# A change to a kernel

A Trainium2 kernel in Tile. Each change is traced through the code before it is run; then its result is given, and at the end why.

## The inputs

From the reference program:

~~~python
D_MODEL = 4096
BATCH = 1
SEQ = 256
DEPTH = 1
CHUNK = 64
LEFT_CHUNKS = 8
BAND = LEFT_CHUNKS + 1
ATT_WIDTH = D_MODEL // 2
CONV_WIDTH = D_MODEL - ATT_WIDTH
N_HEADS = 16
HEAD_DIM = ATT_WIDTH // N_HEADS
MAX_REL = 256
CONV_K = 31
PLE_DIM = 256
EPS = 1e-6
NEG_INF = -1e30
IN_COLS = 4 * ATT_WIDTH + 3 * CONV_WIDTH
kernel_name = "hymba_chunked_attn_conformer_conv_block"
_drawn_inputs = setup_inputs
def setup_inputs(seed: int = 0) -> dict:
    key = jax.random.key(seed)
    ks = jax.random.split(key, 20)
    n = jax.random.normal
    f = jnp.float32
    return {
        "x": n(ks[0], (BATCH, SEQ, D_MODEL), f),
        "p": n(ks[1], (DEPTH, BATCH, SEQ, PLE_DIM), f),
        "norm_in_g": 1.0 + 0.05 * n(ks[2], (DEPTH, D_MODEL), f),
        "w_in": n(ks[3], (DEPTH, D_MODEL, IN_COLS), f) * D_MODEL ** -0.5,
        "rel_table": 0.1 * n(ks[4], (DEPTH, N_HEADS, 2 * MAX_REL + 1), f),
        "w_dw": n(ks[5], (DEPTH, CONV_K, CONV_WIDTH), f) * CONV_K ** -0.5,
        "b_dw": 0.02 * n(ks[6], (DEPTH, CONV_WIDTH), f),
        "conv_ln_g": 1.0 + 0.05 * n(ks[7], (DEPTH, CONV_WIDTH), f),
        "conv_ln_b": 0.02 * n(ks[8], (DEPTH, CONV_WIDTH), f),
        "w_pw": n(ks[9], (DEPTH, CONV_WIDTH, CONV_WIDTH), f) * CONV_WIDTH ** -0.5,
        "b_pw": 0.02 * n(ks[10], (DEPTH, CONV_WIDTH), f),
        "attn_out_g": 1.0 + 0.05 * n(ks[11], (DEPTH, ATT_WIDTH), f),
        "conv_out_g": 1.0 + 0.05 * n(ks[12], (DEPTH, CONV_WIDTH), f),
        "w_out": n(ks[13], (DEPTH, D_MODEL, D_MODEL), f) * D_MODEL ** -0.5,
        "ple_norm_g": 1.0 + 0.05 * n(ks[14], (DEPTH, D_MODEL), f),
        "w_ple_gate": n(ks[15], (DEPTH, D_MODEL, D_MODEL), f) * D_MODEL ** -0.5,
        "b_ple_gate": 0.02 * n(ks[16], (DEPTH, D_MODEL), f),
        "w_ple": n(ks[17], (DEPTH, PLE_DIM, D_MODEL), f) * PLE_DIM ** -0.5,
        "final_g": 1.0 + 0.05 * n(ks[18], (D_MODEL,), f),
    }
def setup_inputs(seed=0):
    import zlib
    import numpy as np
    out = dict(_drawn_inputs(seed))
    spreads = {}
    factors = {'b_dw': 3.814,
     'conv_ln_g': 2.827,
     'conv_ln_b': 8.0,
     'b_pw': 5.087,
     'attn_out_g': 3.434,
     'conv_out_g': 3.451,
     'ple_norm_g': 27.21,
     'b_ple_gate': 64.0}
    for name, (base, spread) in spreads.items():
        noise = np.random.default_rng([zlib.crc32(name.encode()), seed]).standard_normal(out[name].shape)
        drawn = base * np.exp(spread * noise) if base else spread * noise
        out[name] = __import__('jax').numpy.asarray(drawn.astype(out[name].dtype))
    for name, factor in factors.items():
        out[name] = (out[name] * factor).astype(out[name].dtype)
    return out
~~~

## The kernel

This version passes the check below. Parts that the changes do not touch are left out, as marked.

~~~python
from collections import deque
from contextlib import ExitStack, contextmanager
from functools import partial
import concourse.bass as bass
import concourse.tile as tile
from concourse import mybir
from concourse.masks import make_identity
from concourse._compat import with_exitstack
F32 = mybir.dt.float32
F32R = mybir.dt.float32r
AF = mybir.ActivationFunctionType
ALU = mybir.AluOpType
AX = mybir.AxisListType
P = 128
NB = 512
KC = 2
WARM = (5, 3, 2)
EPS = 1e-6
NEG = -1e30
@with_exitstack
def hybrid_block(
    ctx: ExitStack,
# ... lines 23 to 43 left out
):
    nc = tc.nc
    _, T, D = x.shape
    NH = T // P
    AW = attn_out_g.shape[1]
    CW = conv_out_g.shape[1]
    H = rel_table.shape[1]
    HD = AW // H
    TAPS = w_dw.shape[1]
    PAD = TAPS - 1
    PLE = p.shape[3]
    KD = D // P
    KCW = CW // P
    GH = NB // HD
    MAXR = (rel_table.shape[2] - 1) // 2
    assert HD == P and NH == 2
    sides = [tc.nc.default_side, bass.opposite_side(tc.nc.default_side)]
    def pool(name, bufs, stack=ctx, side=0, **kw):
        return stack.enter_context(tc.tile_pool(name=name, bufs=bufs, side=sides[side], **kw))
    cpool = pool("cpool", 1)
    act = pool("act", 8)
    wpool = pool("wpool", 5)
    big = pool("big", 8)
    keep = pool("keep", 1)
    ps_acc = pool("ps_acc", 4, space=bass.MemoryType.PSUM)
    ps_tmp = pool("ps_tmp", 4, space=bass.MemoryType.PSUM)
    first_scratch, first_sums = ExitStack(), ExitStack()
    spool = pool("spool", 2, first_scratch, 1)
    upool = pool("upool", 2, first_sums)
    more = None
    def tmp_psum():
        return ps_tmp.tile([P, 512], F32, tag="tmp", name="tmp_ps")
    pin = tc.keep_in_program_order
    gin_rows = spool.tile([KD, P], F32, tag="s", name="gin_rows")
    nc.sync.dma_start(gin_rows, norm_in_g[0].rearrange("(k q) -> k q", q=P))
    o_q, o_k, o_v, o_za = 0, AW, 2 * AW, 3 * AW
    o_a, o_g, o_zc = 4 * AW, 4 * AW + CW, 4 * AW + 2 * CW
    w_in0 = w_in[0]
    x_first = act.tile([P, NH, NB], F32, tag="act", name="xin")
    def two_columns(w, kb, col, apart):
        rows = w[kb * P : (kb + 1) * P, :]
        return bass.AP(
            tensor=rows.tensor, offset=rows.offset + col,
            ap=[list(rows.ap[0]), [apart, 2], [1, NB]],
        )
    w_first = [wpool.tile([P, 2, NB], F32, tag="w", name="wt") for _ in range(2)]
    for j, col in enumerate((o_a, o_g)):
        nc.scalar.dma_start(w_first[0][:, j], w_in0[:P, col : col + NB])
    for lo, hi in ((0, P), (P, 2 * P), (2 * P, NB)):
        nc.sync.dma_start(
            x_first[:, :, lo:hi], x[0, :, lo:hi].rearrange("(h q) n -> q h n", q=P)
        )
    pin(nc.sync.dma_start(w_first[1], two_columns(w_in0, 1, o_a, o_g - o_a)))
    idle = spool.tile([P, NB], mybir.dt.bfloat16, tag="pT", name="idle")
    nc.vector.memset(idle, 0.0)
    idle_out = cpool.tile([P, 1], F32, name="idle_out")
    pin(nc.scalar.activation(idle_out, idle[:, :1], AF.Sigmoid))
    idle_ps = tmp_psum()
    def warm(n):
        for _ in range(n):
            pin(nc.tensor.matmul(idle_ps, idle[:, :P], idle, start=True, stop=True))
    warm(WARM[0])
    ident = cpool.tile([P, P], F32, name="ident")
    make_identity(nc, ident)
    mean_w = spool.tile([P, P], F32, name="mean_w", bufs=1)
    nc.gpsimd.memset(mean_w, 1.0 / CW)
    mhalf = cpool.tile([P, NH], F32, name="mhalf")
    nc.gpsimd.memset(mhalf, -0.5)
    def rsqrt(dst, src, n):
        nc.vector.tensor_scalar(dst, src, 1.0 / n, EPS, ALU.mult, ALU.add)
        nc.gpsimd.tensor_tensor(dst, dst, mhalf[:, : dst.shape[1]], ALU.pow)
    gin_ps = tmp_psum()
    pin(nc.tensor.transpose(gin_ps[:, :KD], gin_rows, ident[:KD, :KD]))
    warm(WARM[1])
    g_in = cpool.tile([P, KD], F32, name="g_in")
    pin(nc.vector.tensor_copy(g_in, gin_ps[:, :KD]))
    def big_tile(pool=None):
        return (pool or big).tile([P, 4, 2, T], F32R, tag="big", name="big_t")
    def split_from_psum(dst, i, src, scale):
        hi, lo = dst[:, i, 0, :], dst[:, i, 1, :]
        return (
            nc.scalar.activation(hi, src, AF.Identity, scale=scale),
            nc.vector.scalar_tensor_tensor(
                lo, src, scale, hi.bitcast(F32), ALU.mult, ALU.subtract
            ),
        )
    last_transpose = []
    def transposed(src, blocks, then=lambda ins: None):
        pt = tmp_psum()
        for i, b in enumerate(blocks):
            for h in range(NH):
                last_transpose[:] = [
                    nc.tensor.transpose(
                        pt[:, i * T + h * P : i * T + (h + 1) * P],
                        src[:, h, b * P : (b + 1) * P],
                        ident,
                    )
                ]
                then(*last_transpose)
        return [pt[:, i * T : (i + 1) * T] for i in range(len(blocks))]
    later = deque()
    def fill(n):
        with queued_behind(recent[1:]):
            for _ in range(min(n, len(later))):
                later.popleft()()
    def weight_parts(w, col, k0, kc, tiles=None):
        wt = wpool.tile([P, KC, NB], F32, tag="w", name="wt")
        nc.sync.dma_start(
            wt[:, :kc, :],
            w[k0 * P : (k0 + kc) * P, col : col + NB].rearrange("(k q) n -> q k n", q=P),
        )
        return parts_of(wt, kc, tiles)[0]
    def part_tiles():
        return [wpool.tile([P, KC, NB], F32R, tag=tag, name=tag, bufs=3) for tag in ("wh", "wl")]
    def parts_of(wt, kc, tiles=None):
        if tiles is None:
            tiles = part_tiles()
        wh, wl = tiles
        made = (
            nc.scalar.copy(wh[:, :kc, :], wt[:, :kc, :]),
            nc.vector.tensor_tensor(
                wl[:, :kc, :], wt[:, :kc, :], wh[:, :kc, :].bitcast(F32), ALU.subtract
            ),
        )
        recent[:] = made
        return (wh, wl), made
    recent = []
    @contextmanager
    def queued_behind(made):
        with ExitStack() as queued:
            for ins in made:
                queued.enter_context(tc.issue_after(ins.ins))
            yield
    def accumulate(acc, h, lhs, kb, wh, wl, k, kblocks, then=lambda ins: None):
        t, i = lhs[kb // 4], kb % 4
        xh = t[:, i, 0, h * P : (h + 1) * P]
        xl = t[:, i, 1, h * P : (h + 1) * P]
        for kind in range(3):
            a, b = ((xh, wh), (xl, wh), (xh, wl))[kind]
            then(
                nc.tensor.matmul(
                    acc, a, b[:, k, :],
                    start=kb == 0 and kind == 0, stop=kb == kblocks - 1 and kind == 2,
                )
            )
    def product(w, col, lhs, kblocks, pool=None, tag="acc", fills=2):
        acc = [
            (pool or ps_acc).tile([P, NB], F32, tag=tag, name=f"acc{h}") for h in range(NH)
        ]
        for k0 in range(0, kblocks, KC):
            kc = min(KC, kblocks - k0)
            wh, wl = weight_parts(w, col, k0, kc)
            for k in range(kc):
                for h in range(NH):
                    accumulate(acc[h], h, lhs, k0 + k, wh, wl, k, kblocks)
            fill(fills)
        return acc
    def sum_rows():
        return [spool.tile([P, NB], F32, tag="row", name="comb", bufs=3) for _ in range(2)]
    def combined_parts(dst, at, s, a, a01, a11, g, then=lambda ins: None):
        a00, a10 = a[:, :P], a[:, P:]
        s3, s5, s2, s4 = (s[:, i * P : (i + 1) * P] for i in range(4))
# ... lines 206 to 210 left out
        def split():
            hi, lo = dst[:, at : at + 2, 0, :], dst[:, at : at + 2, 1, :]
            src = s.rearrange("q (i t) -> q i t", t=T)
            then(nc.scalar.copy(hi, src))
            then(nc.vector.tensor_tensor(lo, src, hi.bitcast(F32), ALU.subtract))
        return split
    def combine(dst, at, pts, g):
        a, s = sum_rows()
        nc.scalar.activation(a[:, :T], pts[0], AF.Identity, scale=g[:, :1])
        combined_parts(dst, at, s, a[:, :T], pts[1][:, :P], pts[1][:, P:], g[:, 1:2])()
    def combine_again(dst, at, t, i, rows, then=lambda ins: None):
        a, s = rows
        then(
            nc.vector.tensor_tensor(
                a.rearrange("q (i t) -> q i t", t=T), t[:, i : i + 2, 0, :].bitcast(F32),
                t[:, i : i + 2, 1, :].bitcast(F32), ALU.add,
            )
        )
        return combined_parts(dst, at, s, a[:, :T], a[:, T : T + P], a[:, T + P :], 1.0, then)
    def comb_tile(combs, n_kept=0):
        if len(combs) < D // NB // 2 - 1 + n_kept:
            combs.append(big_tile(more))
        else:
            combs.append(keep.tile([P, 4, 2, T], F32R, tag="comb", name="comb_t"))
    def operand(src, g, c, tiles, combs, pool=None, combined=True):
        t = big_tile(pool)
        if c % 2 == 0:
            comb_tile(combs)
        for pair in range(2):
            blocks = (2 * pair, 2 * pair + 1)
            pts = transposed(src, blocks)
            for b, pt in zip(blocks, pts):
                split_from_psum(t, b, pt, g[:, b : b + 1])
            if pair == 0 and combined:
                combine(combs[c // 2], 2 * (c % 2), pts, g[:, :2])
        tiles.append(t)
    def pair_parts(src):
        tiles = [upool.tile([P, 2, NB], F32R, tag=tag, name=tag) for tag in ("uh", "ul")]
        return parts_of(src, 2, tiles)[0]
    def units(text):
        return [(int(u.rstrip("*+")), u[-1] if u[-1] in "*+" else "") for u in text.split()]
    dense = units("1 0* 3 2* 5 4* 6* 7 8* 9 10* 11 12* 14* 13 15")
    first = units("0 1 3 5 7 9 11 13 15 2* 8 4* 10 6* 12 14")
    early = units("1 3 5 0+ 7 9 2+ 11 13 4+ 15 8 6+ 10 12 14")
    early_six = units("1 3 5 7 0* 9 2* 11 4* 13 6* 15 8* 10* 12 14")
    early_fills = (5, 6, 1, 5, 6, 1, 5, 6, 1, 5, 6, 1, 2, 5, 5, 4)
# ... lines 257 to 260 left out
        w, col, lhs, comb, order, on_helpers, ahead=None, fills=(0,), on_begin=None, apart=NB,
        left=(), begin=None,
    ):
        c = [[ps_acc.tile([P, NB], F32, tag="acc", name=f"acc{h}{j}") for j in range(2)] for h in range(NH)]
# ... lines 265 to 267 left out
        for n, (_, seven) in enumerate(order[: len(order) - n_left]):
# ... lines 269 to 271 left out
        made, held = [], []
# ... lines 273 to 286 left out
        def add(name, x, w2, n, final, kinds=range(3), then=lambda ins: None):
            for kind in kinds:
                a, b = ((x[0], w2[0]), (x[1], w2[0]), (x[0], w2[1]))[kind]
                made.append(
                    nc.tensor.matmul(
                        banks[name], a, b, start=name not in begun,
                        stop=final and ends[name] == n and kind == 2 and not (left and name in "P2 P3 P4"),
                    )
                )
                begun.add(name)
                then(made[-1])
        def block(kb, h):
            t = lhs[kb // 4]
            return [t[:, kb % 4, q, h * P : (h + 1) * P] for q in range(2)]
        def add_plain(n, k, wh, wl, **kw):
            pair = order[n][0]
            for j in range(2):
                for h in range(NH):
                    name = (("P2", "P3"), ("P4", "X"))[h][j]
                    add(name, block(2 * pair + k, h), (wh[:, j], wl[:, j]), n, k == 1, **kw)
        sums = {}
        def sums_ahead(n):
            for m in range(n, min(n + 3, len(order))):
                if order[m][1] != "+" or m in sums:
                    continue
                ua = sums[m] = upool.tile([P, 2, NB], F32, tag="u", name="ua")
                rows = w[2 * order[m][0] * P : (2 * order[m][0] + 1) * P, :]
                step = P * rows.ap[0][0]
                def columns(first, step):
                    return bass.AP(
                        tensor=rows.tensor, offset=rows.offset + first,
                        ap=[list(rows.ap[0]), [step, 2], [1, NB]],
                    )
                nc.sync.dma_start(ua, columns(col + apart, 0))
                nc.gpsimd.dma_start(ua, columns(col, step + apart), accum_op=ALU.add)
        done, after = 0, ExitStack()
        if begin:
            done, behind = begin(add_plain)
            for ins in behind:
                after.enter_context(tc.issue_after(ins.ins))
        last_seven = max((n for n, (_, seven) in enumerate(order) if seven), default=None)
        for n, (pair, seven) in enumerate(order):
            if n < done:
# ... lines 330 to 333 left out
            for k in range(2):
                wt = wpool.tile([P, 2, NB], F32, tag="w", name="wt")
                if seven == "+" and k == 0:
                    nc.sync.dma_start(wt[:, 0], w[2 * pair * P : (2 * pair + 1) * P, col : col + NB])
                else:
                    nc.sync.dma_start(wt, two_columns(w, 2 * pair + k, col, apart))
                wts.append(wt)
            sums_ahead(n)
            if n >= len(order) - n_left:
                for k in range(2):
                    tiles = left[2 * (n - len(order) + n_left) + k]
                    held.append((2 * pair + k, parts_of(wts[k], 2, tiles and tiles())[0]))
                fill(fills[n % len(fills)])
                continue
            if not seven:
                for k in range(2):
                    add_plain(n, k, *parts_of(wts[k], 2)[0])
                fill(fills[n % len(fills)])
                continue
            begins = not helper
            if begins:
                for name in ("P1", "P5", "P7", "P6"):
                    helper[name] = ps_tmp.tile([P, NB], F32, tag="tmp", name=f"acc_{name}")
# ... lines 357 to 363 left out
            else:
                ua = upool.tile([P, 2, NB], F32, tag="u", name="ua")
# ... lines 366 to 370 left out
            if seven != "+":
                ub = upool.tile([P, 2, NB], F32, tag="u", name="ub")
# ... lines 373 to 375 left out
            recent[:] = latest
            first = len(made)
            def s_of(i):
                t, at = comb[pair] if isinstance(comb, dict) else (comb[pair // 4], pair % 4)
                return [t[:, at + i // 2, q, (i % 2) * P : (i % 2 + 1) * P] for q in range(2)]
            k0, k1 = 2 * pair, 2 * pair + 1
# ... lines 382 to 390 left out
            if begins:
                tc.add_manual_dep(
                    made[first].ins, last_transpose[0].ins.name,
                    mybir.DependencyInfo(mybir.DependencyClass.NoSync, mybir.DependencyReason.DATA),
                    reason="transposes before the helpers take their banks",
                )
            if n == last_seven:
                on_helpers(helper)
            fill(fills[n % len(fills)])
        after.close()
        return (c, add_left) if left else c
    tt, stt = nc.vector.tensor_tensor, nc.vector.scalar_tensor_tensor
    QUARTERS = ((0, 0), (1, 0), (0, 1), (1, 1))
    def helper_sums(helper, z):
        nc.scalar.copy(z[1][0], helper["P1"])
        tt(z[1][0], helper["P6"], z[1][0], ALU.add)
        tt(z[0][1], helper["P5"], z[1][0], ALU.add)
        tt(z[1][0], helper["P7"], z[1][0], ALU.add)
        tt(z[1][1], helper["P5"], z[1][0], ALU.add)
    def sum_tiles():
        t = [spool.tile([P, NH, NB], F32, tag="stage", name="z") for _ in range(2)]
        return t, [[t[j][:, h] for j in range(2)] for h in range(NH)]
    def scaled_pair(w, col, apart, order, r, fills, **kw):
        t, z = [], []
        def on_helpers(helper):
            for dst, src in zip((t, z), sum_tiles()):
                dst.extend(src)
            nc.scalar.activation(z[0][0], helper["P1"], AF.Identity, scale=r[:, :1])
            helper_sums(helper, z)
            for h, j in QUARTERS[1:]:
                nc.scalar.activation(z[h][j], z[h][j], AF.Identity, scale=r[:, h : h + 1])
        c = mixed_product(w, col, xT, xS, order, on_helpers, fills=fills, apart=apart, **kw)
        for h, j in QUARTERS:
            stt(
                z[h][j], c[h][j], r[:, h : h + 1], z[h][j],
                ALU.mult, ALU.subtract if j else ALU.add,
            )
        return t
    def square_sum(dst, src, scale=1.0):
        junk = spool.tile([P, NB], mybir.dt.bfloat16, tag="junk", name="junk", bufs=1)
        return nc.scalar.activation(junk[:, : src.shape[1]], src, AF.Square, scale=scale, accum_out=dst)
    def rstd_of(partial, n, name):
        r = cpool.tile([P, partial.shape[1]], F32, name=name)
        nc.vector.tensor_reduce(r, partial, AX.X, ALU.add)
        rsqrt(r, r, n)
        return r
    ssq_x = cpool.tile([P, NH, D // NB], F32, name="ssq_x")
    xT = []
    xS = {}
    for c in range(0, 4, 2):
        if c:
            t = upool.tile([P, 4, 2, T], F32R, tag="big", name="big_t", bufs=1)
        else:
            t = keep.tile([P, 4, 2, T], F32R, tag="comb", name="comb_t")
        xS.update({2 * c: (t, 0), 2 * c + 2: (t, 2)})
    r_x = cpool.tile([P, NH], F32, name="r_x")
    def combinations(c, then=lambda ins: None):
        rest = []
        def begin():
            rows = spool.tile([P, 2, NB], F32, tag="stage", name="comb")
            rest.append(
                combine_again(*xS[2 * c], xT[c], 0, (rows[:, 0], rows[:, 1]), then)
            )
        return begin, lambda: rest.pop()()
    def first_pairs(add):
        xin, weights, made = [x_first], [w_first], {}
        n_x = D // NB
        def load(n):
            weights.append([])
            for k in range(2):
                t = wpool.tile([P, 2, NB], F32, tag="w", name="wt")
                pin(nc.sync.dma_start(t, two_columns(w_in0, 2 * first[n][0] + k, o_a, o_g - o_a)))
                weights[n].append(t)
            if n < n_x:
                t = act.tile([P, NH, NB], F32, tag="act", name="xin")
                src = x[0, :, n * NB : (n + 1) * NB].rearrange("(h q) n -> q h n", q=P)
                pin(nc.sync.dma_start(t, src))
                xin.append(t)
        def parts(n, k):
            made[n, k], both = parts_of(weights[n][k], 2)
            for ins in both:
                pin(ins)
        def high(k, cols=slice(0, 2)):
            pin(nc.vector.tensor_copy(made[0, k][0][:, cols], w_first[k][:, cols]))
        def low(k):
            wh, wl = made[0, k]
            pin(nc.vector.tensor_tensor(wl, w_first[k], wh.bitcast(F32), ALU.subtract))
        def operands(c, *banks):
            pts = [zip(blocks, transposed(xin[c], blocks, then=pin)) for blocks in banks]
            for b, pt in (one for turn in zip(*pts) for one in turn):
                both = split_from_psum(xT[c], b, pt, g_in[:, 4 * c + b : 4 * c + b + 1])
                last[:] = [*(pin(i) for i in both), *last_transpose]
        def products(n, k, *kinds):
            for kind in kinds or (range(3),):
                add(n, k, *made[n, k], kinds=kind, then=pin)
        last = []
        sums = deque(part for c in range(1, 4) for part in combinations(c, pin))
        xT.append(big_tile())
        load(1)
        for k in range(2):
# ... lines 491 to 506 left out
        for n in range(1, n_x + 1):
# ... lines 508 to 511 left out
            for h in range(NH):
                pin(square_sum(ssq_x[:, h, n - 1 : n], xin[n - 1][:, h, :]))
            if n >= 3:
                for dst, src in parameter_loads[2 * (n - 3) : 2 * (n - 2)]:
                    pin(nc.scalar.dma_start(dst, src))
            if n == n_x:
                parameters(pin)
# ... lines 519 to 521 left out
            if n < n_x:
                xT.append(big_tile())
                operands(n, (0, 1), (2, 3))
                parts(n + 1, 1)
            if n == n_x - 1:
                behind[:] = last
            products(n, 1, *split)
        nc.vector.tensor_reduce(r_x, ssq_x, AX.X, ALU.add)
        rsqrt(r_x, r_x, D)
        later.extend(combinations(0))
        return n_x + 1, behind
    rows = [(conv_ln_g, KCW), (conv_ln_b, KCW), (b_dw, KCW), (attn_out_g, AW // P),
            (conv_out_g, KCW), (ple_norm_g, KD)]
    n_rows = sum(n for _, n in rows)
    at = [sum(n for _, n in rows[:i]) for i in range(len(rows))]
    prm_rows = spool.tile([n_rows, P], F32, tag="s", name="prm_rows")
    DWC = 4
    DWR = TAPS * KCW // DWC
    dw_rows = spool.tile([DWR, DWC, P], F32, tag="hd", name="dw_rows", bufs=5)
    taps = w_dw[0].rearrange("t (b j q) -> (t b) j q", j=DWC, q=P)
    parameter_loads = [
        (prm_rows[r0 : r0 + n, :], src[0].rearrange("(k q) -> k q", q=P))
        for (src, n), r0 in zip(rows, at)
    ] + [
        (dw_rows[lo:hi], taps[lo:hi])
        for lo, hi in ((0, DWR // 32 * 32), (DWR // 32 * 32, DWR))
    ]
    prm = cpool.tile([P, n_rows], F32, name="prm")
    ln_g, ln_b, bdw, ga, gc, gp = (prm[:, a : a + n] for a, (_, n) in zip(at, rows))
    dw = spool.tile([P, KCW, TAPS], F32, name="dw", bufs=1)
    def parameters(then):
# ... lines 553 to 570 left out
    def conv_tap(cv, uT, i, b, k):
        if k == PAD:
            nc.vector.tensor_scalar(
                cv[:, i, :], uT[:, i, :], dw[:, b, k : k + 1], bdw[:, b : b + 1], ALU.mult, ALU.add
            )
        else:
            nc.vector.scalar_tensor_tensor(
                cv[:, i, PAD - k :], uT[:, i, : T + k - PAD], dw[:, b, k : k + 1],
                cv[:, i, PAD - k :], ALU.mult, ALU.add,
            )
    def more_combinations(pair):
        if pair in (7, 9):
            c = (pair + 1) // 2
            xS[2 * c] = act.tile([P, 2, 2, T], F32R, tag="act", name="comb_x"), 0
            later.extendleft(reversed(combinations(c)))
    def glu_conv(c):
        if c == 0:
            sg, gate = scaled_pair(
                w_in0, o_a, o_g - o_a, first, r_x, (1,), begin=first_pairs
            )
        else:
            last = c == CW // NB - 1
            sg, gate = scaled_pair(
                w_in0, o_a + c * NB, o_g - o_a, *((early_six, r_x, six_fills) if last else (early, r_x, early_fills)),
                ahead=more_combinations if last else None,
            )
        for h in range(NH):
            nc.scalar.activation(gate[:, h, :], gate[:, h, :], AF.Sigmoid)
            tt(sg[:, h, :], sg[:, h, :], gate[:, h, :], ALU.mult)
        uT = spool.tile([P, 4, T], F32, tag="hd", name="uT", bufs=5)
        for pair in range(2):
            pt = tmp_psum()
            for i in range(2):
                for h in range(NH):
                    b = 2 * pair + i
                    nc.tensor.transpose(
                        pt[:, i * T + h * P : i * T + (h + 1) * P],
                        sg[:, h, b * P : (b + 1) * P],
                        ident,
                    )
            nc.scalar.copy(
                uT[:, 2 * pair : 2 * pair + 2, :], pt.rearrange("q (i t) -> q i t", t=T)
            )
        cv = act.tile([P, 4, T], F32, tag="act", name="cv")
        for i in range(4):
            for k in reversed(range(TAPS)):
                later.append(partial(conv_tap, cv, uT, i, 4 * c + i, k))
        conv.append(cv)
    uS = []
    def layer_norm_swish():
        add = nc.vector.tensor_tensor
        st = {}
        def hd_tile(name):
            return spool.tile([P, 4, T], F32, tag="hd", name=name, bufs=5)
        def fold(s):
            add(s[:, :2, :], s[:, :2, :], s[:, 2:, :], ALU.add)
            add(s[:, 0, :], s[:, 0, :], s[:, 1, :], ALU.add)
            return s[:, 0, :]
        def stat(key, m, scale=1.0):
            st[key] = cpool.tile([P, T], F32, tag="ln_stat", name=key)
            nc.scalar.activation(st[key], m, AF.Identity, scale=scale)
        def mean(s):
            m = tmp_psum()
            nc.tensor.matmul(m[:, :T], mean_w, fold(s), start=True, stop=True)
            stat("mu", m[:, :T])
        def total(c):
            if c == 0:
                st["s"] = hd_tile("lnsum")
                add(st["s"], conv[0], conv[1], ALU.add)
            elif c > 1:
                add(st["s"], st["s"], conv[c], ALU.add)
        def center(c, i):
            cv = conv[c]
            nc.vector.tensor_tensor(cv[:, i, :], cv[:, i, :], st["mu"], ALU.subtract)
        def square(c):
            s = hd_tile("sq")
            nc.scalar.activation(s, conv[c], AF.Square)
            if c == 0:
                st["q"] = s
            else:
                add(st["q"], st["q"], s, ALU.add)
        def variance(s):
            s = fold(s)
            m = tmp_psum()
            for h in range(NH):
                nc.tensor.matmul(
                    m[:, h : h + 1], s[:, h * P : (h + 1) * P], mean_w[:, :1],
                    start=True, stop=True,
                )
            st["r"] = cpool.tile([P, NH], F32, name="r_ln")
            rsqrt(st["r"], m[:, :NH], 1)
        def spread(s):
            m = tmp_psum()
            for h in range(NH):
                d = s[:, 0, h * P : (h + 1) * P]
                nc.vector.tensor_scalar(d, ident, st["r"][:, h : h + 1], None, ALU.mult)
                nc.tensor.matmul(m[:, h * P : (h + 1) * P], mean_w, d, start=True, stop=True)
            stat("rs", m[:, :T], float(CW))
        def swish(c, i):
            cv, b = conv[c], 4 * c + i
            nc.vector.tensor_tensor(cv[:, i, :], cv[:, i, :], st["rs"], ALU.mult)
            nc.scalar.activation(
                cv[:, i, :], cv[:, i, :], AF.Silu,
                scale=ln_g[:, b : b + 1], bias=ln_b[:, b : b + 1],
            )
        def split(c, i):
            if i == 0:
                assert more is not None
                uS.append(big_tile(more))
            hi, lo = uS[c][:, i, 0, :], uS[c][:, i, 1, :]
            nc.scalar.copy(hi, conv[c][:, i, :])
            nc.vector.tensor_tensor(lo, conv[c][:, i, :], hi.bitcast(F32), ALU.subtract)
        n = len(conv)
        rest = [lambda: None] * 4
        later.extend(partial(total, c) for c in range(n))
        later.append(lambda: mean(st["s"]))
        later.extend(rest)
        for c in range(n):
            later.extend(partial(center, c, i) for i in range(4))
            later.append(partial(square, c))
        later.append(lambda: variance(st["q"]))
        later.extend(rest)
        later.append(lambda: spread(st["s"]))
        later.extend(rest)
        for c in range(n):
            later.extend(partial(swish, c, i) for i in range(4))
        for c in range(n):
            later.extend(partial(split, c, i) for i in range(4))
    y_a = []
    ssq_a = cpool.tile([P, NH, AW // NB], F32, name="ssq_a")
    def to_heads(st, name):
        t = spool.tile([P, GH, T], F32, tag="hd", name=name, bufs=5)
        for pair in range(GH // 2):
            pt = tmp_psum()
            for i in range(2):
                for h in range(NH):
                    b = 2 * pair + i
                    nc.tensor.transpose(
                        pt[:, i * T + h * P : i * T + (h + 1) * P],
                        st[:, h, b * P : (b + 1) * P],
                        ident,
                    )
            nc.scalar.copy(
                t[:, 2 * pair : 2 * pair + 2, :], pt.rearrange("q (i t) -> q i t", t=T)
            )
        return t
    def attention(g, qT, kT, v, bias):
        y = act.tile([P, NH, NB], F32, tag="act", name="y_a")
        for hd in range(GH):
            sp = tmp_psum()
            nc.tensor.matmul(sp[:, :P], qT[:, hd, :P], kT[:, hd, :P], start=True, stop=True)
            nc.tensor.matmul(sp[:, P : P + T], qT[:, hd, P:], kT[:, hd, :], start=True, stop=True)
            s = spool.tile([P, P + T], F32, tag="s", name="s")
            nm = spool.tile([P, NH], F32, tag="nm", name="nm")
            den = spool.tile([P, NH], F32, tag="den", name="den")
            for h, (lo, hi) in enumerate(((0, P), (P, P + T))):
                n = hi - lo
                nc.vector.scalar_tensor_tensor(
                    s[:, lo:hi], sp[:, lo:hi], HD ** -0.5, bias[:, hd, n - 1 :: -1],
                    ALU.mult, ALU.add,
                )
                nc.vector.tensor_reduce(nm[:, h : h + 1], s[:, lo:hi], AX.X, ALU.max, negate=True)
                nc.scalar.activation(
                    s[:, lo:hi], s[:, lo:hi], AF.Exp, bias=nm[:, h : h + 1],
                    accum_out=den[:, h : h + 1],
                )
            nc.vector.reciprocal(den, den)
            pt = tmp_psum()
            for j in range(3):
                nc.tensor.transpose(pt[:, j * P : (j + 1) * P], s[:, j * P : (j + 1) * P], ident)
            pT = spool.tile([P, 3 * P], F32, tag="pT", name="pT")
            nc.scalar.copy(pT, pt[:, : 3 * P])
            o = tmp_psum()
            vc = slice(hd * HD, (hd + 1) * HD)
            nc.tensor.matmul(o[:, :HD], pT[:, :P], v[:, 0, vc], start=True, stop=True)
            nc.tensor.matmul(o[:, HD : 2 * HD], pT[:, P : 2 * P], v[:, 0, vc], start=True, stop=False)
            nc.tensor.matmul(o[:, HD : 2 * HD], pT[:, 2 * P :], v[:, 1, vc], start=False, stop=True)
            for h in range(NH):
                nc.scalar.activation(
                    y[:, h, vc], o[:, h * HD : (h + 1) * HD], AF.Identity, scale=den[:, h : h + 1]
                )
        for h in range(NH):
            square_sum(ssq_a[:, h, g : g + 1], y[:, h, :])
        y_a.append(y)
    def heads(g):
        nonlocal more
        bias = spool.tile([P, GH, T], F32, tag="hd", name="bias", bufs=5)
        span = 2 * MAXR + 1
        nc.sync.dma_start(
            bias,
            bass.AP(
                tensor=rel_table.tensor,
                offset=rel_table.offset + g * GH * span + MAXR + P - (T - 1),
                ap=[[1, P], [span, GH], [1, T]],
            ),
        )
        nc.gpsimd.memset(bias[: P // 2, :, : P // 2], NEG)
        q, k = scaled_pair(w_in0, o_q + g * NB, o_k - o_q, early, r_x, (4,) if g == n_g - 1 else early_fills)
        qT, kT = to_heads(q, "qT"), to_heads(k, "kT")
        if g == n_g - 1:
            first_sums.close()
            more = pool("more", 4)
        accv = product(w_in0, o_v + g * NB, xT, KD)
        v = spool.tile([P, NH, NB], F32, tag="hd", name="v", bufs=5)
        for h in range(NH):
            nc.scalar.activation(v[:, h, :], accv[h], AF.Identity, scale=r_x[:, h : h + 1])
        attention(g, qT, kT, v, bias)
    n_g = H // GH
    assert n_g == CW // NB
    glu_conv(0)
    for g in range(n_g):
        if g + 1 < n_g:
            glu_conv(g + 1)
        else:
            layer_norm_swish()
        heads(g)
    r_a = rstd_of(ssq_a, AW, "r_a")
    def broadcast_row(src, n0, n, **kw):
        kw = kw or dict(tag="row", bufs=3)
        t = spool.tile([P, n], F32, name="row", **kw)
        nc.sync.dma_start(
            t, bass.AP(tensor=src.tensor, offset=src.offset + n0, ap=[[0, P], [1, n]])
        )
        return t
    fill(len(later))
    point = units("1 3 4 5 0* 6 2* 7"), units("0 1 2 3 4 5 6 7")
    uC = {}
    for c in range(2):
        uC[2 * c] = act.tile([P, 2, 2, T], F32R, tag="act", name="comb_u"), 0
        scratch = spool.tile([P, 2, NB], F32, tag="stage", name="comb")
        combine_again(*uC[2 * c], uS[c], 0, (scratch[:, 0], scratch[:, 1]))()
    first_scratch.close()
    spool = upool = pool("lpool", 2, side=1)
    y_c = []
    ssq_c = cpool.tile([P, NH, CW // NB], F32, name="ssq_c")
    for c0, order in zip(range(0, CW // NB, 2), point):
        row = broadcast_row(b_pw, c0 * NB, 2 * NB, tag="stage")
        rows = [row[:, j * NB : (j + 1) * NB] for j in range(2)]
        ys, z = [], []
        def y_tiles():
            ys.extend(act.tile([P, NH, NB], F32, tag="act", name="y_c") for _ in range(2))
        def on_helpers(helper):
            y_tiles()
            z.extend([ys[j][:, h, :] for j in range(2)] for h in range(NH))
            tt(z[0][0], helper["P1"], rows[0], ALU.add)
            helper_sums(helper, z)
            for h, j in QUARTERS[1:]:
                tt(z[h][j], z[h][j], rows[j], ALU.subtract if j else ALU.add)
        acc = mixed_product(w_pw[0], c0 * NB, uS, uC, order, on_helpers)
        if not z:
            y_tiles()
        for h, j in QUARTERS:
            y = ys[j][:, h, :]
            if z:
                tt(y, acc[h][j], y, ALU.subtract if j else ALU.add)
            else:
                tt(y, acc[h][j], rows[j], ALU.add)
            square_sum(ssq_c[:, h, c0 + j : c0 + j + 1], y)
        y_c.extend(ys)
    nc.scalar.activation(idle_out, ssq_c[:, 0, 1:2], AF.Silu)
    r_c = rstd_of(ssq_c, CW, "r_c")
    xS = [xS[0][0]]
    for c in range(2, D // NB):
        if c % 2 == 0:
            comb_tile(xS, 1)
        combine_again(xS[c // 2], 2 * (c % 2), xT[c], 0, sum_rows())()
    def gated(ys, c0, col, r_y, order, ahead):
        _, z = sum_tiles()
        def on_helpers(helper):
            nc.scalar.copy(z[0][0], helper["P1"])
            helper_sums(helper, z)
        acc = mixed_product(w_in0, col + c0 * NB, xT, xS, order, on_helpers, ahead=ahead, fills=(2,))
        for h, j in QUARTERS:
            zz, y = z[h][j], ys[c0 + j][:, h, :]
            tt(zz, acc[h][j], zz, ALU.subtract if j else ALU.add)
            nc.scalar.activation(zz, zz, AF.Silu, scale=r_x[:, h : h + 1])
            later.append(partial(stt, y, y, r_y[:, h : h + 1], zz, ALU.mult, ALU.mult))
    def before_last(make):
        return lambda pair: make(0) if pair == dense[-1][0] else None
    yT, yS = [], []
    def y_ahead(pair):
        while len(yT) < min(pair // 2 + 2, D // NB):
            c = len(yT)
            if c == D // NB - 2:
                fill(len(later))
            y, g, at = (y_a[c], ga, 4 * c) if c < len(y_a) else (y_c[c - len(y_a)], gc, 4 * (c - len(y_a)))
            operand(
                y, g[:, at : at + 4], c, yT, yS, None if c else more, combined=c < D // NB - 1
            )
        if pair == late[9][0]:
            rest = []
            later.append(
                lambda: rest.append(combine_again(yS[-1], 2, yT[-1], 0, sum_rows()))
            )
            later.append(lambda: rest.pop()())
    for ys, o_z, r_y in ((y_a, o_za, r_a), (y_c, o_zc, r_c)):
        for c0 in range(0, len(ys), 2):
            last = ys is y_c and c0 + 2 == len(ys)
            gated(
                ys, c0, o_z, r_y, dense,
                before_last(y_ahead) if last else None,
            )
    hs, hT, hS = [], [], []
    pT = []
    def embedding():
        pin = spool.tile([P, NH, PLE], F32, tag="row", name="pin", bufs=3)
        nc.sync.dma_start(pin, p[0, 0].rearrange("(h q) n -> q h n", q=P))
        pT.append(big_tile(more))
        for b, pt in enumerate(transposed(pin, range(PLE // P))):
            split_from_psum(pT[0], b, pt, 1.0)
    def h_ahead(pair):
        while len(hT) < min(pair // 2 + 2, D // NB):
            c = len(hT)
            operand(hs[c], gp[:, 4 * c : 4 * c + 4], c, hT, hS)
            if len(hT) == D // NB:
                embedding()
    ssq_h = cpool.tile([P, NH, D // NB], F32, name="ssq_h")
    for c0 in range(0, D // NB, 2):
        for j in range(2):
            hc = act.tile([P, NH, NB], F32, tag="act", name="hc")
# ... lines 891 to 895 left out
        def on_helpers(helper):
            _, z = sum_tiles()
            h00, h01, h10, h11 = (hs[c0 + j][:, h, :] for h in range(NH) for j in range(2))
            tt(h00, helper["P1"], h00, ALU.add)
            helper_sums(helper, z)
            tt(h01, h01, z[0][1], ALU.subtract)
            tt(h10, h10, z[1][0], ALU.add)
            tt(h11, h11, z[1][1], ALU.subtract)
        acc = mixed_product(
            w_out[0], c0 * NB, yT, yS, dense if c0 else late, on_helpers,
            ahead=y_ahead if c0 == 0 else before_last(h_ahead) if c0 + 2 == D // NB else None,
            fills=(2,),
        )
        for h, j in QUARTERS:
            hc = hs[c0 + j][:, h, :]
            tt(hc, acc[h][j], hc, ALU.add)
            later.append(partial(square_sum, ssq_h[:, h, c0 + j : c0 + j + 1], hc))
    fill(len(later))
    r_h = rstd_of(ssq_h, D, "r_h")
    n_f = D // NB
    ssq_f = cpool.tile([P, NH, n_f + 2], F32, name="ssq_f")
    nc.vector.memset(ssq_f[:, :, :1], EPS)
    square_f = partial(square_sum, scale=D ** -0.5)
    def gated_pair(c0, order, ahead):
        _, z = sum_tiles()
        rows, fgs = [], []
        def on_begin():
            rows.extend(broadcast_row(b_ple_gate, (c0 + j) * NB, NB) for j in range(2))
        def on_helpers(helper):
            stt(z[0][0], helper["P1"], r_h[:, :1], rows[0], ALU.mult, ALU.add)
            helper_sums(helper, z)
            for h, j in QUARTERS[1:]:
                zz = z[h][j]
                stt(
                    zz, zz, r_h[:, h : h + 1], rows[j],
                    ALU.mult, ALU.subtract if j else ALU.add,
                )
            fgs.extend(broadcast_row(final_g, (c0 + j) * NB, NB) for j in range(2))
        acc = mixed_product(
            w_ple_gate[0], c0 * NB, hT, hS, order, on_helpers, ahead=ahead, fills=(4,),
            on_begin=on_begin,
        )
        pacc = [
            product(w_ple[0], (c0 + j) * NB, pT, PLE // P, pool=ps_tmp, tag="tmp", fills=0)
            for j in range(2)
        ]
# ... lines 942 to 951 left out
    for c0 in range(0, n_f - 2, 2):
        gated_pair(c0, dense if c0 else late, None if c0 else h_ahead)
    c0 = n_f - 2
    _, z = sum_tiles()
    def kept():
        t = big_tile(more).rearrange("q a b t -> q (a b t)")
        return [
            t[:, i * 2 * NB : (i + 1) * 2 * NB].rearrange("q (j n) -> q j n", n=NB)
            for i in range(2)
        ]
    rows, fgs = [], []
    def on_begin():
        rows.extend(broadcast_row(b_ple_gate, (c0 + j) * NB, NB) for j in range(2))
    def scaled(h, j):
        zz = z[h][j]
        return stt(zz, zz, r_h[:, h : h + 1], rows[j], ALU.mult, ALU.subtract if j else ALU.add)
    def on_helpers(helper):
        stt(z[0][0], helper["P1"], r_h[:, :1], rows[0], ALU.mult, ALU.add)
        helper_sums(helper, z)
        fgs.extend(broadcast_row(final_g, (c0 + j) * NB, NB) for j in range(2))
    acc, add_left = mixed_product(
        w_ple_gate[0], c0 * NB, hT, hS, final, on_helpers, fills=(4,), on_begin=on_begin,
        left=[None] * 3 + [kept] * 3,
    )
    fill(len(later))
    w_p = []
    for j in range(2):
        wt = wpool.tile([P, 2, NB], F32, tag="w", name="wt")
# ... lines 980 to 983 left out
    def embedded(h, j):
        pacc = ps_tmp.tile([P, NB], F32, tag="tmp", name="pacc")
        for k in range(PLE // P):
            accumulate(pacc, h, pT, k, *w_p[j], k, PLE // P, then=pin)
        return pacc
    def gate(h, j, a, op, cols=slice(0, NB)):
        gt = z[h][j][:, cols]
        pin(stt(gt, a, r_h[:, h : h + 1], gt, ALU.mult, op))
        pin(nc.scalar.activation(gt, gt, AF.Sigmoid))
    def add_gated(h, j, pacc, at, cols=slice(0, NB)):
        gt, hc = z[h][j][:, cols], hs[c0 + j][:, h, cols]
        pin(tt(gt, pacc[:, cols], gt, ALU.mult))
        pin(tt(hc, hc, gt, ALU.add))
        return partial(square_f, ssq_f[:, h, at : at + 1], hc)
    def weigh(h, j):
        pin(tt(z[h][j], hs[c0 + j][:, h, :], fgs[j], ALU.mult))
    end = cpool.tile([P, 2, NH], F32, name="end")
    def sum_of(h, at):
        s = end[:, 0, h : h + 1]
        pin(nc.vector.tensor_reduce(s, ssq_f[:, h, :at], AX.X, ALU.add))
        return s
    def rstd_with(h, s, at):
        r = end[:, 1, h : h + 1]
        pin(tt(r, ssq_f[:, h, at : at + 1], s, ALU.add))
        nc.gpsimd.tensor_tensor(r, r, mhalf[:, :1], ALU.pow)
        return r
    def store(h, r, blocks=range(n_f)):
        for c in blocks:
            t = hs[c][:, h, :] if c < c0 else z[h][c - c0]
            if c % 2:
                pin(nc.scalar.activation(t, t, AF.Identity, scale=r))
            else:
                pin(nc.vector.tensor_scalar(t, t, r, None, ALU.mult))
            nc.sync.dma_start(out[0, h * P : (h + 1) * P, c * NB : (c + 1) * NB], t)
# ... lines 1018 to 1036 left out
    for i, cols in enumerate(halves):
        part = ps_acc.tile([P, NB], F32, tag="acc", name="part")
# ... lines 1039 to 1051 left out
_INS = ['x', 'p', 'norm_in_g', 'w_in', 'rel_table', 'w_dw', 'b_dw', 'conv_ln_g', 'conv_ln_b',
        'w_pw', 'b_pw', 'attn_out_g', 'conv_out_g', 'w_out', 'ple_norm_g', 'w_ple_gate',
        'b_ple_gate', 'w_ple', 'final_g']
_OUTS = [((1, 256, 4096), 'float32')]
def kernel(**inputs):
# ... lines 1057 to 1063 left out
    for name in _INS:
        a = _np.ascontiguousarray(inputs[name])
        arrays[f"in_{name}_dram"] = a
        args.append(nc.dram_tensor(f"in_{name}_dram", a.shape, _mybir.dt.from_np(a.dtype), kind="ExternalInput").ap())
    for i, (shape, dtype) in enumerate(_OUTS):
        dt = _mybir.dt.from_np(_np.dtype(dtype))
        args.append(nc.dram_tensor(f"out_{i}_dram", shape, dt, kind="ExternalOutput").ap())
# ... lines 1071 to 1076 left out
~~~

## The check

Each version is built for the chip and then run in the instruction-level simulator with its race detector on. The run must end, and the outputs must be finite and agree with the reference within bounds. A version can fail by a data race, a semaphore race, a deadlock, NaN or inf, wrong values, a read of memory that it has not written, or a refusal by the build. The simulator fills memory that was never written with NaN and refuses most reads of bytes that still belong to an earlier tile. Tile gives a tile its slot at its first write; tiles of one tag take their slots in the order in which the code first writes them, while other ready work may be reordered; a deadlock over slots is found when the kernel is built.

## Change 1, to the kernel above

~~~diff
--- before.py
+++ after.py
@@ -135,7 +135,7 @@
                 last_transpose[:] = [
                     nc.tensor.transpose(
                         pt[:, i * T + h * P : i * T + (h + 1) * P],
-                        src[:, h, b * P : (b + 1) * P],
+                        src[:, h, b] if len(src.shape) == 4 else src[:, h, b * P : (b + 1) * P],
                         ident,
                     )
                 ]
@@ -407,13 +407,14 @@
         tt(z[0][1], helper["P5"], z[1][0], ALU.add)
         tt(z[1][0], helper["P7"], z[1][0], ALU.add)
         tt(z[1][1], helper["P5"], z[1][0], ALU.add)
-    def sum_tiles():
-        t = [spool.tile([P, NH, NB], F32, tag="stage", name="z") for _ in range(2)]
+    def sum_tiles(**kw):
+        kw = kw or dict(tag="stage")
+        t = [spool.tile([P, NH, NB], F32, name="z", **kw) for _ in range(2)]
         return t, [[t[j][:, h] for j in range(2)] for h in range(NH)]
-    def scaled_pair(w, col, apart, order, r, fills, **kw):
+    def scaled_pair(w, col, apart, order, r, fills, home={}, **kw):
         t, z = [], []
         def on_helpers(helper):
-            for dst, src in zip((t, z), sum_tiles()):
+            for dst, src in zip((t, z), sum_tiles(**home)):
                 dst.extend(src)
             nc.scalar.activation(z[0][0], helper["P1"], AF.Identity, scale=r[:, :1])
             helper_sums(helper, z)
@@ -428,7 +429,8 @@
         return t
     def square_sum(dst, src, scale=1.0):
         junk = spool.tile([P, NB], mybir.dt.bfloat16, tag="junk", name="junk", bufs=1)
-        return nc.scalar.activation(junk[:, : src.shape[1]], src, AF.Square, scale=scale, accum_out=dst)
+        to = junk.rearrange("q (g d) -> q g d", d=src.shape[2]) if len(src.shape) == 3 else junk[:, : src.shape[1]]
+        return nc.scalar.activation(to, src, AF.Square, scale=scale, accum_out=dst)
     def rstd_of(partial, n, name):
         r = cpool.tile([P, partial.shape[1]], F32, name=name)
         nc.vector.tensor_reduce(r, partial, AX.X, ALU.add)
@@ -620,8 +622,6 @@
     def layer_norm_swish():
         add = nc.vector.tensor_tensor
         st = {}
-        def hd_tile(name):
-            return spool.tile([P, 4, T], F32, tag="hd", name=name, bufs=5)
         def fold(s):
             add(s[:, :2, :], s[:, :2, :], s[:, 2:, :], ALU.add)
             add(s[:, 0, :], s[:, 0, :], s[:, 1, :], ALU.add)
@@ -698,8 +698,7 @@
             later.extend(partial(split, c, i) for i in range(4))
     y_a = []
     ssq_a = cpool.tile([P, NH, AW // NB], F32, name="ssq_a")
-    def to_heads(st, name):
-        t = spool.tile([P, GH, T], F32, tag="hd", name=name, bufs=5)
+    def to_heads(st, t):
         for pair in range(GH // 2):
             pt = tmp_psum()
             for i in range(2):
@@ -714,8 +713,9 @@
                 t[:, 2 * pair : 2 * pair + 2, :], pt.rearrange("q (i t) -> q i t", t=T)
             )
         return t
-    def attention(g, qT, kT, v, bias):
-        y = act.tile([P, NH, NB], F32, tag="act", name="y_a")
+    def attention(g):
+        qT, kT, v, bias = qs[g], ks.pop(g), vs.pop(g), biases.pop(g)
+        y = qT.rearrange("q g (h d) -> q h g d", h=NH)
         for hd in range(GH):
             sp = tmp_psum()
             nc.tensor.matmul(sp[:, :P], qT[:, hd, :P], kT[:, hd, :P], start=True, stop=True)
@@ -747,14 +747,16 @@
             nc.tensor.matmul(o[:, HD : 2 * HD], pT[:, 2 * P :], v[:, 1, vc], start=False, stop=True)
             for h in range(NH):
                 nc.scalar.activation(
-                    y[:, h, vc], o[:, h * HD : (h + 1) * HD], AF.Identity, scale=den[:, h : h + 1]
+                    y[:, h, hd], o[:, h * HD : (h + 1) * HD], AF.Identity, scale=den[:, h : h + 1]
                 )
         for h in range(NH):
-            square_sum(ssq_a[:, h, g : g + 1], y[:, h, :])
+            square_sum(ssq_a[:, h, g : g + 1], y[:, h])
         y_a.append(y)
-    def heads(g):
-        nonlocal more
-        bias = spool.tile([P, GH, T], F32, tag="hd", name="bias", bufs=5)
+    qs, ks, vs, biases = {}, {}, {}, {}
+    def hd_tile(name):
+        return spool.tile([P, GH, T], F32, tag="hd", name=name, bufs=5)
+    def load_bias(g):
+        bias = biases[g] = hd_tile("bias")
         span = 2 * MAXR + 1
         nc.sync.dma_start(
             bias,
@@ -765,25 +767,43 @@
             ),
         )
         nc.gpsimd.memset(bias[: P // 2, :, : P // 2], NEG)
-        q, k = scaled_pair(w_in0, o_q + g * NB, o_k - o_q, early, r_x, (4,) if g == n_g - 1 else early_fills)
-        qT, kT = to_heads(q, "qT"), to_heads(k, "kT")
-        if g == n_g - 1:
-            first_sums.close()
-            more = pool("more", 4)
+    def keys(g, fills):
+        q, k = scaled_pair(w_in0, o_q + g * NB, o_k - o_q, early, r_x, fills)
+        qs[g] = act.tile([P, GH, T], F32, tag="act", name="qT")
+        to_heads(q, qs[g])
+        ks[g] = hd_tile("kT")
+        to_heads(k, ks[g])
+    def paired_values(g, order, fills, **kw):
+        vs[g], vs[g + 1] = scaled_pair(w_in0, o_v + g * NB, NB, order, r_x, fills, **kw)
+    def single_values(g):
         accv = product(w_in0, o_v + g * NB, xT, KD)
-        v = spool.tile([P, NH, NB], F32, tag="hd", name="v", bufs=5)
+        vs[g] = spool.tile([P, NH, NB], F32, tag="hd", name="v", bufs=5)
         for h in range(NH):
-            nc.scalar.activation(v[:, h, :], accv[h], AF.Identity, scale=r_x[:, h : h + 1])
-        attention(g, qT, kT, v, bias)
+            nc.scalar.activation(vs[g][:, h, :], accv[h], AF.Identity, scale=r_x[:, h : h + 1])
     n_g = H // GH
-    assert n_g == CW // NB
+    assert n_g == CW // NB == 4
     glu_conv(0)
-    for g in range(n_g):
-        if g + 1 < n_g:
-            glu_conv(g + 1)
-        else:
-            layer_norm_swish()
-        heads(g)
+    glu_conv(1)
+    load_bias(0)
+    keys(0, early_fills)
+    paired_values(0, early, early_fills, home=dict(tag="hd", bufs=5))
+    attention(0)
+    glu_conv(2)
+    load_bias(1)
+    keys(1, early_fills)
+    attention(1)
+    glu_conv(3)
+    load_bias(2)
+    keys(2, early_fills)
+    single_values(2)
+    attention(2)
+    layer_norm_swish()
+    load_bias(3)
+    keys(3, (4,))
+    first_sums.close()
+    more = pool("more", 4)
+    single_values(3)
+    attention(3)
     r_a = rstd_of(ssq_a, AW, "r_a")
     def broadcast_row(src, n0, n, **kw):
         kw = kw or dict(tag="row", bufs=3)
@@ -841,9 +861,11 @@
             helper_sums(helper, z)
         acc = mixed_product(w_in0, col + c0 * NB, xT, xS, order, on_helpers, ahead=ahead, fills=(2,))
         for h, j in QUARTERS:
-            zz, y = z[h][j], ys[c0 + j][:, h, :]
+            zz, y = z[h][j], ys[c0 + j][:, h]
             tt(zz, acc[h][j], zz, ALU.subtract if j else ALU.add)
             nc.scalar.activation(zz, zz, AF.Silu, scale=r_x[:, h : h + 1])
+            if len(y.shape) == 3:
+                zz = zz.rearrange("q (g d) -> q g d", d=HD)
             later.append(partial(stt, y, y, r_y[:, h : h + 1], zz, ALU.mult, ALU.mult))
     def before_last(make):
         return lambda pair: make(0) if pair == dense[-1][0] else None
~~~

### Trace

1. Hunks in order.
 - `transposed`: a 4-D `src` is indexed `src[:, h, b]`.
 - `sum_tiles(**kw)` and `scaled_pair(..., home={})`: the tag of the two `z` tiles becomes selectable.
 - `square_sum`: a 3-D source gets `junk` viewed as `q g d`.
 - `hd_tile` moves out of `layer_norm_swish`.
 - `to_heads(st, t)` takes its destination.
 - `attention(g)`: `y` becomes a view of `qT`.
 - `heads` is split into `load_bias`, `keys`, `paired_values` and `single_values`. qT moves from tag `hd` to `act`, and v of groups 0 and 1 comes from one `scaled_pair` with `home=dict(tag="hd", bufs=5)`.
 - The loop is unrolled.
 - `gated` uses `ys[c0 + j][:, h]` and a 3-D view of `zz`.

2. Does `y` overwrite qT before it is read? `y = qT.rearrange("q g (h d) -> q h g d", h=NH)` has d=128, so `y[:, h, hd]` is `qT[:, hd, h*128:(h+1)*128]`. For hd=0 the score matmuls read `qT[:, 0, :P]` and `qT[:, 0, P:]`. The write of `y[:, 0, 0]` takes `o`, which comes from pT, from `s`, from `sp`, so both reads precede it by data. Head 1 reads columns 256..511, which head 0's write leaves alone; head 3 is the same at 768..1023. Tile also tracks the write-after-read on the one tile. No hazard remains.

3. Layout for the readers of `y`. Old y was `[P, 2, 512]` with head hd at `hd*128`; new `y[:, h, b]` is `[P, 128]` at head b, and `transposed` picks exactly that for b=0..3. The other sources (`xin`, `hc`, `y_c`, `pin`) are 3-D and keep the old slice. In `square_sum`, `y[:, h]` is `[128, 4, 128]`, `junk` becomes `[128, 4, 128]`, and `accum_out` is one column. The Trainium skill describes the accumulator as summing along the free dimension, and all 512 elements lie there in SBUF. `gated` gives `stt` three operands of `[128, 4, 128]`, with `zz` split at d=128 in the same order. For `y_c`, `[:, h]` is 2-D and no view is taken. Dimension 0 steps one partition throughout.

4. Are v values right from the pair? `two_columns(w, kb, col, apart)` with col=`o_v` and apart=NB reads columns 0..511 and 512..1023 of V. `t[0]` and `t[1]` are the two columns, each `[P, NH, NB]`, so `vs[0], vs[1]` match `v[:, 0, vc]` and `v[:, 1, vc]`. The `r_x` scaling sits in `scaled_pair`: the helpers are scaled per h and `stt` multiplies `c[h][j]` by `r[:, h]`. `sums_ahead` uses `col + apart` and row step P, both within `w_in0`. The unseen parts of `mixed_product` receive `apart`, as they did for q and k. `xS` keys 0, 2, 4 and 6 serve the starred pairs 0, 2, 4, 6 of `early`, and `upool` is still open.

5. Tag `hd`, five slots, against pending taps. Taps per conv are 4*31=124. `early_fills` sums to four times 12 plus 16, which is 64. After glu 1, conv0 has 60 taps left and conv1's 124 are queued. `keys(0)` pops 64, so uT0 is finished and conv1 has 120 left. Live are then uT1, bias0, kT0. `paired_values` writes v0 and v1 at n=12, making uT1, bias0, kT0, v0, v1: exactly five. v0 and v1 need the slots of dw_rows and uT0, whose last accesses are already earlier in the code. No wait is circular there.

6. Next trips. After the 64 pops of the pair, conv1 has 56 left; glu 2's 64 pops clear it. uT2 is a sixth tile, and it waits on uT1's taps or on attention(0), neither of which needs uT2. Then v1, uT2, bias1, kT1 are four. At the end of `keys(1)` conv2 has 60 left. During glu 3 and group 2, the worst set is uT3, bias2, kT2, v2, which is four; v1 is released by attention(1). It fits.

7. The layer norm's `hd` tiles. Does the pop count bring `split` before `more` exists? Printed pops before glu 3 were 64+96+64+96 in the old order and are 64+64+64+64+64 now. Both are 320, but now 8 of them find `later` empty, so the layer norm starts at the same pop or up to 8 later. `more` is opened at the same point, after `keys(3)`, so `split` never moves ahead of it. In slots, qT left `hd`. The squares are popped in `keys(3)`, before kT3 and v3 are written, so beside a further square only bias3, lnsum and the kept square are live. That fits the five slots.

8. Tag `act`, eight slots. First writes run cv0, cv1, qT0, cv2, qT1, two comb_x in glu 3, cv3: eight. qT2 and qT3 take the slots of the comb_x tiles, whose readers are the starred steps of glu 3, before `keys(2)`. Do those readers depend on qT2? Their combinations are put at the head of `later` by `extendleft` and run before; the printed lines show no such edge. Old y2 and y3 took the same places. uC comes after `fill(len(later))`, when the splits free the cv tiles. Space is unchanged, since each tag's tile stays at 4 KiB per partition.

9. PSUM. `paired_values` takes four `acc` and four `tmp` banks as `keys` does. Old accumulators end with the `stt` of `keys`, and `to_heads`'s `tmp` tiles are read by its scalar copies. These readers come earlier in code and need nothing from the new product except `hd` room, settled in step 5. The manual dependency names an old `last_transpose`, which precedes it.

10. Names. `hd_tile`, `qs`, `ks`, `vs`, `biases` are set before any call; `layer_norm_swish` finds `hd_tile` in the enclosing function when its closures run. The closures run while `spool` is still the first scratch pool, because `fill(len(later))` precedes the rebinding. `more = pool("more", 4)` now runs in the outer function itself, so dropping `nonlocal` is consistent. Group 1's v is present when attention(1) pops it.

11. Weighing: no step led to a fault. The riskiest new access is attention writing its output over qT, closed by the chain from `sp` through `s`, `pT` and `o` to the write. Next is the five-slot fit at v0 and v1, closed by uT0's taps ending within `keys(0)`. The 3-D accumulate and the unseen lines of `mixed_product` leave some doubt. The forecast is a pass.

Verdict before the run: it passes the check (chance of passing: 84 in 100).

### Result

The version passed the check. It also gave the right result on a Trainium2 chip.

## Why change 1 passed

A near version deadlocked:

~~~text
DeadlockException: Deadlock detected!
Tile z_3047 (needed by I-3051, InstTensorTensor from kernel.py::407) is waiting for a slot of tag 'hd' of pool 'spool' (bufs=5); all of that tag's slots are held by bias_1750, kT_2469, qT_2456, uT_1736, z_3046.
Tile ua_3603 (needed by I-3604, InstDMACopy from kernel.py::320) is waiting for a slot of tag 'u' of pool 'upool' (bufs=2); all of that tag's slots are held by ua_3339, ua_3473.
Tile wh_3358 (needed by I-3360, InstTensorCopy from kernel.py::163) is waiting for a slot of tag 'wh' (without tag= or offset=, a tile's tag is its name) of pool 'wpool' (bufs=3); all of that tag's slots are held by wh_3298, wh_3314, wh_3342.
[cut]
~~~

From that version to this one (the hunks that bear on the fault; 4 others are left out):

~~~diff
--- before.py
+++ after.py
@@ -700,6 +699,5 @@
     y_a = []
     ssq_a = cpool.tile([P, NH, AW // NB], F32, name="ssq_a")
-    def to_heads(st, name):
-        t = spool.tile([P, GH, T], F32, tag="hd", name=name, bufs=5)
+    def to_heads(st, t):
         for pair in range(GH // 2):
             pt = tmp_psum()
@@ -716,6 +714,7 @@
             )
         return t
-    def attention(g, qT, kT, v, bias):
-        y = act.tile([P, NH, NB], F32, tag="act", name="y_a")
+    def attention(g):
+        qT, kT, v, bias = qs[g], ks.pop(g), vs.pop(g), biases.pop(g)
+        y = qT.rearrange("q g (h d) -> q h g d", h=NH)
         for hd in range(GH):
             sp = tmp_psum()
@@ -749,12 +748,14 @@
             for h in range(NH):
                 nc.scalar.activation(
-                    y[:, h, vc], o[:, h * HD : (h + 1) * HD], AF.Identity, scale=den[:, h : h + 1]
+                    y[:, h, hd], o[:, h * HD : (h + 1) * HD], AF.Identity, scale=den[:, h : h + 1]
                 )
         for h in range(NH):
-            square_sum(ssq_a[:, h, g : g + 1], y[:, h, :])
+            square_sum(ssq_a[:, h, g : g + 1], y[:, h])
         y_a.append(y)
-    def heads(g):
-        nonlocal more
-        bias = spool.tile([P, GH, T], F32, tag="hd", name="bias", bufs=5)
+    qs, ks, vs, biases = {}, {}, {}, {}
+    def hd_tile(name):
+        return spool.tile([P, GH, T], F32, tag="hd", name=name, bufs=5)
+    def load_bias(g):
+        bias = biases[g] = hd_tile("bias")
         span = 2 * MAXR + 1
         nc.sync.dma_start(
@@ -767,33 +768,41 @@
         )
         nc.gpsimd.memset(bias[: P // 2, :, : P // 2], NEG)
-        q, k = scaled_pair(w_in0, o_q + g * NB, o_k - o_q, early, r_x, (4,) if g == n_g - 1 else early_fills)
-        qT, kT = to_heads(q, "qT"), to_heads(k, "kT")
-        if g == n_g - 1:
-            first_sums.close()
-            more = pool("more", 4)
-        if g == 0:
-            values.extend(
-                scaled_pair(
-                    w_in0, o_v, NB, early, r_x, early_fills, home=dict(tag="hd", bufs=5)
-                )
-            )
-        elif g > 1:
-            accv = product(w_in0, o_v + g * NB, xT, KD)
-            values.append(spool.tile([P, NH, NB], F32, tag="hd", name="v", bufs=5))
-            for h in range(NH):
-                nc.scalar.activation(
-                    values[g][:, h, :], accv[h], AF.Identity, scale=r_x[:, h : h + 1]
-                )
-        attention(g, qT, kT, values[g], bias)
-    values = []
+    def keys(g, fills):
+        q, k = scaled_pair(w_in0, o_q + g * NB, o_k - o_q, early, r_x, fills)
+        qs[g] = act.tile([P, GH, T], F32, tag="act", name="qT")
+        to_heads(q, qs[g])
+        ks[g] = hd_tile("kT")
+        to_heads(k, ks[g])
+    def paired_values(g, order, fills, **kw):
+        vs[g], vs[g + 1] = scaled_pair(w_in0, o_v + g * NB, NB, order, r_x, fills, **kw)
+    def single_values(g):
+        accv = product(w_in0, o_v + g * NB, xT, KD)
+        vs[g] = spool.tile([P, NH, NB], F32, tag="hd", name="v", bufs=5)
+        for h in range(NH):
+            nc.scalar.activation(vs[g][:, h, :], accv[h], AF.Identity, scale=r_x[:, h : h + 1])
     n_g = H // GH
-    assert n_g == CW // NB
+    assert n_g == CW // NB == 4
     glu_conv(0)
-    for g in range(n_g):
-        if g + 1 < n_g:
-            glu_conv(g + 1)
-        else:
-            layer_norm_swish()
-        heads(g)
+    glu_conv(1)
+    load_bias(0)
+    keys(0, early_fills)
+    paired_values(0, early, early_fills, home=dict(tag="hd", bufs=5))
+    attention(0)
+    glu_conv(2)
+    load_bias(1)
+    keys(1, early_fills)
+    attention(1)
+    glu_conv(3)
+    load_bias(2)
+    keys(2, early_fills)
+    single_values(2)
+    attention(2)
+    layer_norm_swish()
+    load_bias(3)
+    keys(3, (4,))
+    first_sums.close()
+    more = pool("more", 4)
+    single_values(3)
+    attention(3)
     r_a = rstd_of(ssq_a, AW, "r_a")
     def broadcast_row(src, n0, n, **kw):
~~~

The tightest place is tag `hd` with `bufs=5` during the paired V product. At `on_helpers` the live tiles are uT of `glu_conv(1)`, `bias`, `kT` and the two V tiles: five. The line that keeps it at five is `qs[g] = act.tile([P, GH, T], F32, tag="act", name="qT")`. It adds no `act` tile, because `y = qT.rearrange(...)` reuses qT as the output.

In the near version `to_heads` took qT from `hd`. Its message lists the five holders as `bias_1750, kT_2469, qT_2456, uT_1736, z_3046`, with `z_3047` the sixth.

None could be freed first. bias, kT, qT and `z_3046` wait for attention, whose V needs the in-place `helper_sums`, and that waits for `z_3047` at `tt(z[0][1], ...)`. `uT_1736` (likely that of `glu_conv(1)`) needs taps of which 56 of 124 are popped only in `glu_conv(2)`. Those sit behind its weight splits, whose accumulators likely wait for the V product's final `stt`; the `ua_3603` and `wh_3358` lines show that later product stalled.

The rule, a tile waits for a free slot of its tag, is in the message. The version passed the simulator and the chip.

The trace in hindsight. Step 5 decided it, counting uT1, bias0, kT0, v0, v1 as "exactly five"; step 6's "56 left; glu 2's 64 pops clear it" is the count that made the near version's uT wait circular. Recounted: 4*31=124, 48+16=64, then 60, 120 and 56 left, and 320 pops on each side in step 7; all hold.

Step 4 is false in "starred pairs 0, 2, 4, 6 of `early`": `early` marks them with `+` (`0+`, `2+`, `4+`, `6+`).

Steps 4 and 7 leaned on left-out lines of `mixed_product` and `six_fills`. The result settles the doubts of step 11: the 3-D accumulate and the unseen `mixed_product` lines.

To carry over. When a change keeps more tiles alive in a tag with fixed `bufs`, count the live tiles at the new first write, and, where they exceed `bufs`, check that the one whose slot it needs is not released only by queued work popped in a later product that itself waits for that write.
